# A change to a kernel

A Trainium2 kernel in raw Bass. Each change is traced through the code before it is run; then its result is given, and at the end why.

## The inputs

From the reference program:

~~~python
D_MODEL = 1024
BATCH = 1
SEQ = 256
DEPTH = 1
GRID_W = 64
CTX_LEN = 256
D_MIX = D_MODEL
CONV_CH = D_MIX // 2
CONV_WIDTH = 31
N_HEADS = 8
HEAD_DIM = (D_MIX - CONV_CH) // N_HEADS
ATTN_W = N_HEADS * HEAD_DIM
NA_ROWS = 8
NA_COLS = 16
QB_W = 16
KB_W = 32
N_EXPERTS = 16
D_EXPERT = 2048
EC_FACTOR = 2
N_MOD = 6
EPS = 1e-6
NEG_INF = -1e30
W_IN_COLS = 2 * CONV_CH + 3 * ATTN_W
DEPTH_2 = 2
CHUNK = 64
Q_BLOCK = 128
N_A_LAYERS = DEPTH_2 // 2
N_B_LAYERS = DEPTH_2 - N_A_LAYERS
NEG = -1e30
A_HEADS = 16
A_HEAD_DIM = D_MODEL // A_HEADS
IDX_HEADS = 8
IDX_DIM = 64
TOPK_MAX = 256
A_IN_COLS = A_HEADS * A_HEAD_DIM + 2 * A_HEAD_DIM + IDX_HEADS * IDX_DIM + IDX_DIM + IDX_HEADS
N_BUCKETS = 32
MAX_DISTANCE = 128
B_HEADS = 16
QK_NOPE = 64
QK_ROPE = 32
QK_DIM = QK_NOPE + QK_ROPE
V_DIM = 64
KV_LORA = 256
Q_LORA = 384
ROPE_THETA = 10000.0
D_FF = 4 * D_MODEL
_drawn_inputs = setup_inputs
def setup_inputs(seed=0):
    out = dict(first_inputs(seed))
    for name, value in second_inputs(seed + 1).items():
        if name != "x":
            out[name + "_2"] = value
    return out
def setup_inputs(seed=0):
    import zlib
    import numpy as np
    out = dict(_drawn_inputs(seed))
    spreads = {}
    factors = {'norm_mix_g': 3.491,
     'conv_b': 2.843,
     'conv_ln_g': 3.9,
     'conv_ln_b': 3.824,
     'rpb': 5.154,
     'norm_ffn_g': 2.805,
     'a_q_norm_2': 8.0,
     'a_k_norm_2': 8.0,
     'kv_norm_2': 8.0,
     'kv_lora_norm_2': 8.0,
     'k_norm_2': 8.0,
     'b_attn_norm_2': 8.0,
     'b_q_lora_norm_2': 8.0,
     'b_q_norm_2': 8.0}
    for name, (base, spread) in spreads.items():
        noise = np.random.default_rng([zlib.crc32(name.encode()), seed]).standard_normal(out[name].shape)
        drawn = base * np.exp(spread * noise) if base else spread * noise
        out[name] = jnp.asarray(drawn.astype(out[name].dtype))
    for name, factor in factors.items():
        out[name] = (out[name] * factor).astype(out[name].dtype)
    return out
~~~

## The kernel

This version passes the check below. Parts that the changes do not touch are left out, as marked.

~~~python
from contextlib import ExitStack
import numpy as np
import concourse.bass as bass
from concourse import mybir
F32 = mybir.dt.float32
F32R = mybir.dt.float32r
ALU = mybir.AluOpType
ACT = mybir.ActivationFunctionType
AX = mybir.AxisListType.X
P = 128
T = 256
NT = T // P
D = 1024
KD = D // P
# ... lines 15 to 17 left out
GRID_W = 64
# ... lines 19 to 21 left out
NA_HEADS = 8
NA_ROWS, NA_COLS = 8, 16
HD = 64
RPB_R, RPB_C = 2 * NA_ROWS - 1, 2 * NA_COLS - 1
L_CTX = 256
N_EXP = 16
# ... lines 28 to 37 left out
QK_NOPE, QK_ROPE, QK_DIM = 64, 32, 96
KV_LORA, Q_LORA = 256, 384
D_FF = 4 * D
SLOTS = 6
SLOT = 4096
RAW = SLOTS // 2
EARLY = SLOTS - 2
FC = 512
N_FC = D_FF // FC
C_ID, C_TRI, C_ONE, C_IOTA, C_COL, C_COS, C_SIN, C_REV, C_CHR, C_FOLD, C_END = (
# ... lines 48 to 50 left out
V_CB, V_LG, V_LB, V_KVL, V_QL, V_AQ, V_AK, V_KN, V_QN, V_END = 72, 76, 80, 84, 86, 89, 90, 91, 92, 93
def constants():
# ... lines 53 to 61 left out
    first = np.clip(qc - NA_COLS // 2, 0, GRID_W - NA_COLS)
# ... lines 63 to 84 left out
class Banks:
    def __init__(self, full, free, chunk_used):
        self.full, self.free, self.chunk_used = full, free, chunk_used
        self.fills, self.signals, self.at, self.last, self.marks = [0] * 8, [0] * 8, {}, 7, {}
    def add(self, name, chunk=None, among=range(8)):
# ... lines 90 to 92 left out
        self.last = b
# ... lines 94 to 100 left out
    def filled(self, name):
        b, _, n, chunk = self.at[name]
        return (self.full[b], n) if chunk is None else (self.chunk_used, chunk + 1)
    def fill_sem(self, name):
        return self.full[self.at[name][0]]
    def drain_sem(self, name):
        return self.free[self.at[name][0]]
    def wait_free(self, eng, name):
        b, n, _, _ = self.at[name]
        if n:
            eng.wait_ge(self.free[b], n)
    def wait_all_free(self, eng, mark, among=range(8)):
# ... lines 113 to 117 left out
        self.eng, self.sem, self.n, self.turn = eng, sem, 0, 0
# ... lines 119 to 126 left out
def two_blocks(nc, I, out, rel_scratch):
    ctx = ExitStack()
    with ctx:
        def sb(name, shape, dtype=F32, scope=ctx):
            return scope.enter_context(nc.sbuf_tensor(name, shape, dtype))
        sems = {}
        def sem(name):
            if name not in sems:
                sems[name] = ctx.enter_context(nc.semaphore(name))
            return sems[name]
        REGIONS = {"ring": [SLOTS, SLOT], "xn": [NT, D], "feat": [4096], "big": [6144], "mid": [4096], "low": [4096],
                   "prob": [2048]}
        with ExitStack() as overlay:
            ring, xn, feat, big, mid, low, prob = (sb(n, [P] + w, scope=overlay) for n, w in REGIONS.items())
# ... lines 141 to 144 left out
        vT = sb("vT", [P, V_END])
# ... lines 146 to 157 left out
        def cut(region, at, *shape):
            n = int(np.prod(shape))
            v = region[:, at:at + n]
            if len(shape) == 2:
                v = v.rearrange("p (a b) -> p a b", a=shape[0])
            if len(shape) == 3:
                v = v.rearrange("p (a b c) -> p a b c", a=shape[0], b=shape[1])
            return v
# ... lines 166 to 169 left out
        ident, tri, ones, reverse, chkmask_r = (con[:, c:c + P] for c in (C_ID, C_TRI, C_ONE, C_REV, C_CHR))
        fold4 = con[:, C_FOLD:C_FOLD + N_EXP]
        iota, colmask = con[:, C_IOTA:C_IOTA + CAP], con[:, C_COL:C_COL + GRID_W]
        eps, warm = stat(1), stat(1)
# ... lines 174 to 178 left out
        mixT = cut(feat, 0, KD, T)
        bias = cut(big, 0, NT, NA_HEADS, T)
# ... lines 181 to 187 left out
        qT1 = cut(xnf, 0, 4, T)
        kT1 = cut(mid, 0, 4, 512)
        v1 = cut(mid, 2048, 4, 512)
# ... lines 191 to 196 stand in the diff
        pT = [cut(prob, 512 * i, 4, P) for i in range(4)]
        tmp = low[:, 1536:2048]
        G, Gw, gfin = cut(big, 4096, NT, 512), cut(big, 5120, NT, 512), cut(prob, 0, D)
        sgx, xsT, hid, hidT = low[:, 1536:2048], cut(low, 2048, KD, CAP), low[:, 2304:2816], cut(low, 2816, 4, P)
# ... lines 201 to 203 left out
        lgT_sb, wr_shift = low[:, 3328:3584], cut(low, 3072, KD, N_EXP)
# ... lines 205 to 236 left out
        def chunk(src):
            chunks.append(src)
            return len(chunks) - 1
        def mod_chunk(r, kp):
            return chunk(w_mod[2 * P * kp:2 * P * (kp + 1), 2048 * r:2048 * (r + 1)].rearrange("(k p) n -> p k n", p=P))
# ... lines 242 to 251 stand in the diff
        PER_EXP = 12
        chunks += [None] * (PER_EXP * N_EXP)
# ... lines 254 to 267 left out
        def mlp_src(layer, c, down):
            if down:
# ... lines 270 to 275 stand in the diff
        EXTRAS = len(extra) + 1
        RING = (4, 5, 2, 3, 0, 1)
        FIRST_SLOTS = RING[0:4] + (X_MID, X_BIG) + RING[4:6] + (X_FEAT, X_SPARE) + RING[0:2]
        def ring_at(n):
            if n >= FIRST_SPLIT:
                n = FIRST_SPLIT + (n - FIRST_SPLIT) % RAW
# ... lines 282 to 288 stand in the diff
        def high_slot(n):
            return EARLY + early_split.index(n) % 2 if n < FIRST_EXP else RING[(ring_at(n) + RAW) % SLOTS]
# ... lines 291 to 300 left out
        def held(n, k):
            return place(n).rearrange("p (k n) -> p k n", k=k)
# ... lines 303 to 321 left out
        banks = Banks([sem(f"bank_full{b}") for b in range(8)], [sem(f"bank_free{b}") for b in range(8)], chunk_used)
        def group(*names, chunk=None, among=range(8)):
            for i, name in enumerate(names):
                banks.add(name, chunk if i == len(names) - 1 else None, among)
# ... lines 326 to 329 left out
        lower = range(4)
        group("a0", "a1", chunk=proj["a"], among=lower)
        group(*(f"cT{i}" for i in range(4)), among=range(4, 8))
        group("g0", among=lower)
        group("g1", chunk=proj["g"], among=lower)
        group("mod1", among=[6], chunk=mods[1, 3])
# ... lines 336 to 373 stand in the diff
        group(*(f"hT{i}" for i in range(4)), among=range(6))
        for i in range(2):
            group(f"pa{i}0", f"pa{i}1", chunk=pa_c[i])
# ... lines 377 to 381 left out
        group("qiT0", "qiT1", "wi", "kiT", "kT", "ix0", "ix1", "ix2", "ix3", "ix4", "ix5",
              among=[b for b in unscored if b != held_back])
# ... lines 384 to 432 left out
        def hi_out(name):
            return sem("hi_out"), in_parts.index(name) + 1
        def tile_step(i):
            return i // 8, P * (i // 8 + 1), 2
        def na_pair(j):
            return j // 4, j % 4
        def drained(name):
            b, n, _, _ = banks.at[name]
            return banks.free[b], n + 1
        def bk(name):
            return bank[banks.bank(name)]
# ... lines 444 to 451 left out
        ln_st, ln_mv, ln_sd, ln_r = stat(2 * 6), stat(2 * 2), stat(2), stat(2)
# ... lines 453 to 455 left out
        logits, shift = stat(NT * N_EXP).rearrange("p (t e) -> p t e", t=NT), stat(N_EXP)
        hs, qs = ([stat(NT * HEADS) for _ in range(3)] for _ in range(2))
        wis = stat(NT * IDX_HEADS).rearrange("p (t h) -> p t h", t=NT)
        at_m, at_s, at_r = (stat(8).rearrange("p (b h) -> p b h", b=4) for _ in range(3))
# ... lines 460 to 462 left out
        def _(sp):
# ... lines 464 to 474 left out
            sp.dma_start(a_rows[0], chunks[n][:, 0:4, :]).then_inc(sem("a_first"), 16)
            stream(mods[0, 3], chunks[mods[0, 3]])
# ... lines 477 to 483 stand in the diff
                    w = I["w_gate" if i < 4 else "w_up"][0, e, 2 * P * (i % 4):2 * P * (i % 4 + 1), :]
                else:
                    w = I["w_down"][0, e, 4 * P * (i - 8):4 * P * (i - 7), :]
                return w.rearrange("(p k) n -> p k n", p=P)
            for i in range(PER_EXP):
                if slot(FIRST_EXP + i) in (X_MID, X_BIG):
                    sp.wait_ge(*banks.filled(f"naO{N_NA - 1}"))
                if slot(FIRST_EXP + i) == X_FEAT:
                    sp.wait_ge(chunk_used, wo1[1] + 1)
# ... lines 493 to 523 left out
        def _(pool):
# ... lines 525 to 529 left out
            def weights_low(n):
                width = width_of(n)
                pool.wait_ge(sem("w_high"), split_no(n) + 1)
                pool.tensor_tensor(low_part(n, width), loaded(n, width), high(n, width).bitcast(F32), ALU.subtract)\
                    .then_inc(sem("w_low_in"), 1)
            rpb = I["rpb"]
            def bias_rows(t, h0, n, dst):
                for odd in range(2):
                    qr = 2 * t + odd
                    p0 = GRID_W * (1 - odd)
                    src = bass.AP(rpb.tensor, (h0 * RPB_R + NA_ROWS - 1 - qr) * RPB_C + NA_COLS - GRID_W,
                                  [[1, GRID_W], [RPB_R * RPB_C, n], [1, SPAN]])
                    pool.dma_start(dst[p0:p0 + GRID_W, :].rearrange("p (h c) -> p h c", c=SPAN), src).then_inc(sem("ld_bias"), 16)
            def a_parts(half):
                return [half_of(v(proj["a"], SLOT), half) for v in (low_part, loaded, high)]
# ... lines 545 to 557 stand in the diff
            pool.wait_ge(sem("xf"), 2 * NT)
            pool.wait_ge(sem("rel_saved"), 16)
            pool.dma_start(strips, bass.AP(rel_scratch.tensor, 0, [[1, P], [REL, HEADS], [1, 384]]))\
                .then_inc(sem("ld_strips"), 16)
            pool.memset(low[:, 3072:3840], 0.0).then_inc(sem("pad_cleared"), 1)
# ... lines 563 to 586 left out
            def split_both(n):
# ... lines 588 to 591 left out
                for part in range(8):
                    cs = slice(width * part, width * (part + 1))
                    pool.tensor_copy(high(n, 8 * width)[:, cs], loaded(n, 8 * width)[:, cs]).then_inc(sem("w_high_pool"), 1)
                    pool.wait_ge(sem("w_high_pool"), 8 * wo3.index(n) + part + 1)
# ... lines 596 to 606 left out
        def _(act):
# ... lines 608 to 650 left out
            act.wait_ge(sem("eps"), 1)
# ... lines 652 to 655 left out
            def weights_high(n, b=0, part=0, of=1, gain=None):
# ... lines 657 to 665 left out
                else:
                    for k in range(KD):
                        last = act.activation(split_as(n, KD, width // KD)[0][:, k, :], held_as(n, chunks[n])[:, k, :], ACT.Copy,
                                              scale=vT[:, gain + k:gain + k + 1])
# ... lines 670 to 672 left out
            def inputs_high(who, name):
                for i in range(4):
# ... lines 675 to 677 left out
                    for k in (2 * i, 2 * i + 1):
                        last = act.activation(hx[who][0][:, k, :], bk(f"{name}{i}")[:, (k % 2) * T:(k % 2 + 1) * T], ACT.Identity,
                                              bias=mvec(0, who, k), scale=A1[:, who, k:k + 1])
# ... lines 681 to 685 left out
            for half in range(2):
                act.wait_ge(*(loads(proj["a"]) if half else (sem("a_first"), 16)))
# ... lines 688 to 696 left out
            for dst, src in ((kn_bc, I["k_norm_2"].rearrange("(a d) -> a d", a=1)), (qn_bc, I["b_q_norm_2"])):
                act.dma_start(dst[:, :], src[:, QK_NOPE:].to_broadcast([P, QK_ROPE])).then_inc(sem("ld_kn"), 16)
# ... lines 699 to 705 left out
            for i in range(2):
                act.wait_ge(*banks.filled(f"q{i}"))
                act.activation(qT1[:, 2 * i:2 * i + 2, :].rearrange("p a (t b) -> p (a t) b", t=NT)[:, :, ::-1],
# ... lines 709 to 725 stand in the diff
                        act.wait_ge(sem("na_max"), 2 * j + h + 1)
                        act.activation(na_p[2 * (j % 2) + h], bk(f"naS{j}{h}")[:, :], ACT.Exp, bias=at_m[:, j % 4, h:h + 1],
# ... lines 728 to 737 stand in the diff
                    for h in range(2):
# ... lines 739 to 746 stand in the diff
                    _, n, heads = tile_step(i)
                    act.wait_ge(sem(pre + "_max"), i + 1)
                    for h in range(heads):
# ... lines 750 to 753 left out
                def high_out(j):
                    rows, tokens = pair_rows(j)
                    act.wait_ge(*banks.filled(f"{pre}X{j}"))
                    act.activation(parts_out[0][:, rows, tokens],
                                   bk(f"{pre}X{j}")[:, 0:T].rearrange("p (a b) -> p a b", a=2), ACT.Copy).then_inc(sem(pre + "_hi"), 1)
                exp(0)
                for i in range(N_AT):
# ... lines 761 to 764 left out
                    act.activation(pT[i % 4][:, 0:n, :], bk(f"{pre}T{i}")[:, 0:n * P].rearrange("p (a b) -> p a b", a=n),
                                   ACT.Copy).then_inc(banks.drain_sem(f"{pre}T{i}"), 1)
                    if i >= 3 and i % 2:
                        high_out((i - 3) // 2)
                    if between:
# ... lines 770 to 781 stand in the diff
                    if v is None:
                        last = act.activation(dst[0][:, 2 * i:2 * i + 2, :],
                                              bk(f"{name}{i}")[:, :].rearrange("p (a b) -> p a b", a=2), ACT.Copy)
                    else:
                        for k in (2 * i, 2 * i + 1):
                            last = act.activation(dst[0][:, k, :], bk(f"{name}{i}")[:, (k % 2) * T:(k % 2 + 1) * T], ACT.Copy,
                                                  scale=vT[:, v + k:v + k + 1])
# ... lines 789 to 813 left out
            for i in (1, 3):
                act.wait_ge(*banks.filled(f"x2T{i}"))
                act.activation(xT2[:, 2 * i:2 * i + 2, :], bk(f"x2T{i}")[:, :].rearrange("p (a b) -> p a b", a=2),
                               ACT.Copy).then_inc(banks.drain_sem(f"x2T{i}"), 1)
# ... lines 818 to 823 left out
            with act.Fori(0, N_EXP) as e:
                act.wait_ge(chunk_used, e * PER_EXP + FIRST_EXP + 4)
                act.activation(sgx, GATE[:, :], ACT.Silu).then_inc(sem("ex_silu"), 1)
            warm_root()
            ss, rs, _ = norms["rf"]
            for t in range(NT):
                act.wait_ge(sem("ex_sum"), NT * (N_EXP - 1) + t + 1)
# ... lines 831 to 889 left out
            def queries_out(pair):
                for i in pair:
                    act.wait_ge(*banks.filled(f"q2T{i}"))
                    act.activation(qT2[:, 2 * i:2 * i + 2, :], bk(f"q2T{i}")[:, :].rearrange("p (a b) -> p a b", a=2), ACT.Copy,
                                   scale=vT[:, V_AQ:V_AQ + 1]).then_inc(banks.drain_sem(f"q2T{i}"), 1)
# ... lines 895 to 981 left out
        def _(pe):
            def need(n, turn=0):
                full, count = loads(n)
                pe.wait_ge(full, count + turn)
            def used(ins):
                ins.then_inc(chunk_used, 1)
            def end(ins, name):
                ins.then_inc(chunk_used if banks.at[name][3] is not None else banks.fill_sem(name), 1)
# ... lines 990 to 1034 left out
            def mod_products(r, kp):
                n = mods[r, kp]
                need(n)
                if kp == 0:
                    banks.wait_free(pe, f"mod{r}")
                for kk in range(2):
                    k = 2 * kp + kk
                    for j in range(4):
                        last = pe.matmul(bk(f"mod{r}")[32 * j:32 * j + 32, :], sc[:, k, :],
                                         held(n, 2)[:, kk, 512 * j:512 * j + 512], start=(k == 0), stop=(k == KD - 1))
                used(last)
            def mod_turn(r):
                pe.wait_ge(*drained(f"mod{r}"))
                banks.wait_free(pe, f"modT{r}")
                for c in range(4):
                    last = pe.transpose(bk(f"modT{r}")[:, c * P:(c + 1) * P], modrow[r][:, c * P:(c + 1) * P], ident)
                end(last, f"modT{r}")
# ... lines 1052 to 1090 left out
            def conv_turn():
                pe.wait_ge(sem("conv_tap"), 4 * TAPS)
                for t in range(NT):
                    banks.wait_free(pe, f"yc{t}")
# ... lines 1095 to 1100 stand in the diff
                if name != "v":
                    feature_major(name, proj[name], hx if name == "k" else hx[0:1])
                else:
                    need_split(proj["v"])
# ... lines 1105 to 1111 stand in the diff
                    mod_products(1, "gqkv".index(name))
            def mod_broadcast(i):
                n = (4, 5, 10, 11)[i]
                j = n % 4
# ... lines 1116 to 1159 stand in the diff
                    scores(i)
                def turn_out(j):
# ... lines 1162 to 1171 left out
                for i in range(N_AT + 2):
# ... lines 1173 to 1181 left out
                    if 0 < i <= N_AT:
# ... lines 1183 to 1189 left out
                        end(last, f"{pre}O{i - 1}")
                    if i >= 3 and i % 2:
                        turn_out((i - 3) // 2)
# ... lines 1193 to 1238 stand in the diff
                                 skip_group_check=True)
            turn_tokens(x, "x2T", half_ready=lambda t, d: (sem("x1"), 2 * t + d + 1))
# ... lines 1241 to 1333 left out
            def project(i, tiles=range(NT)):
# ... lines 1335 to 1337 left out
                for t in tiles:
                    first = i == 0 and t == 0
# ... lines 1340 to 1527 left out
        def _(dve):
            link = Link(dve, sem("dve_order"))
            def split(ap, a):
                return ap.rearrange("p (a b) -> p a b", a=a)
# ... lines 1532 to 1554 left out
            def weights_low(n, turn=0, part=0, of=1):
                width = width_of(n)
                cs = slice(width * part // of, width * (part + 1) // of)
                if part == 0:
                    dve.wait_ge(sem("w_high"), high_no(n) + 1 + turn)
                last = dve.tensor_tensor(low_part(n, width)[:, cs], loaded(n, width)[:, cs], high(n, width)[:, cs].bitcast(F32),
                                         ALU.subtract)
                if part == of - 1:
                    last.then_inc(sem("w_low"), 1)
            dve.memset(eps, EPS).then_inc(sem("eps"), 1)
# ... lines 1565 to 1569 left out
            dve.tensor_copy(vT[:, V_MIX:], bk("vT")[:, V_MIX:V_END]).then_inc(banks.drain_sem("vT"), 1)
# ... lines 1571 to 1577 left out
            def mod_row(r):
                dve.wait_ge(*banks.filled(f"mod{r}"))
                dve.wait_ge(sem("ld_brow"), 64)
                dve.tensor_tensor(modrow[r], bk(f"mod{r}")[:, :], bias_row[r], ALU.add)\
                    .then_inc(banks.drain_sem(f"mod{r}"), 1)
            def mod_columns(r):
                dve.wait_ge(*banks.filled(f"modT{r}"))
                src = bk(f"modT{r}")[:, :].rearrange("p (c j g) -> p c j g", c=4, j=4)[:, :, :, 0:2]
                dve.tensor_copy(modT[:, r, :, :, :], src).then_inc(banks.drain_sem(f"modT{r}"), 1)
# ... lines 1587 to 1658 left out
            def broadcast_row(i):
                dve.wait_ge(*banks.filled(f"bc{i}"))
                rows = slice(0, P) if i < 2 else slice(64 * (i - 2), 64 * (i - 1))
                dst = g1bc[:, 512 * i:512 * (i + 1)] if i < 2 else g2y[rows, :]
                dve.tensor_copy(dst, bk(f"bc{i}")[rows, :]).then_inc(banks.drain_sem(f"bc{i}"), 1)
            def conv_moments():
# ... lines 1665 to 1670 left out
                last.then_inc(sem("ln_var"), 1)
            def conv_normed():
                dve.wait_ge(sem("ln_sd"), 1)
# ... lines 1674 to 1680 left out
            dve.wait_ge(chunk_used, proj["g"] + 1)
            for t, h0, n, held_rows in bias_at:
                windows = bass.AP(held_rows.tensor, held_rows.offset, [held_rows.ap[0], [SPAN, n], [RPB_C, rows_of], [1, GRID_W]])
# ... lines 1684 to 1689 stand in the diff
                def maximum(j, h):
                    t, c = na_pair(j)
                    s = bk(f"naS{j}{h}")
# ... lines 1693 to 1719 stand in the diff
                    s = split(bk(f"{pre}S{i}")[:, 0:2 * n], 2)
                    dve.wait_ge(*banks.filled(f"{pre}S{i}"))
# ... lines 1722 to 1728 left out
                def output(i):
                    dve.wait_ge(*drained(f"{pre}S{i}"))
                    link(dve.reciprocal(at_r[:, i % 4, :], at_s[:, i % 4, :]))
                    dve.wait_ge(*banks.filled(f"{pre}O{i}"))
                    first = HD * head_at(i, 0)
                    dve.tensor_tensor(split(token_out[:, i // 8, first:first + 2 * HD], 2), split(bk(f"{pre}O{i}")[:, 0:2 * HD], 2),
                                      at_r[:, i % 4, :].unsqueeze(2).to_broadcast([P, 2, HD]), ALU.mult)                        .then_inc(banks.drain_sem(f"{pre}O{i}"), 1)
# ... lines 1736 to 1742 left out
                for i in range(N_AT):
# ... lines 1744 to 1749 left out
                    if between:
                        between(i)
                output(N_AT - 1)
# ... lines 1753 to 1770 stand in the diff
            for j in range(2):
                n = 6 + j
                last = dve.tensor_copy(B2[:, 4 * j:4 * j + 4], modT[:, n // 4, :, n % 4, 0])
            link(last)
# ... lines 1775 to 1780 stand in the diff
            for t in range(NT):
                for n in range(2):
                    dve.wait_ge(*banks.filled(f"wo{t}{n}"))
                    dve.tensor_tensor(tmp, bk(f"wo{t}{n}")[:, :], g1bc[:, 512 * n:512 * n + 512], ALU.mult)\
                        .then_inc(banks.drain_sem(f"wo{t}{n}"), 1)
                    dve.wait_ge(*drained(f"wo{t}{n}"))
# ... lines 1787 to 1793 stand in the diff
                    if (t, n) == (1, 0):
                        normed("r2", xn, x, D, 0).then_inc(sem("r2_xn"), 1)
            for i in (0, 2):
                dve.wait_ge(*banks.filled(f"x2T{i}"))
                dve.tensor_copy(xT2[:, 2 * i:2 * i + 2, :], split(bk(f"x2T{i}")[:, :], 2)).then_inc(banks.drain_sem(f"x2T{i}"), 1)
# ... lines 1799 to 1803 left out
            dve.wait_ge(*drained("shift"))
# ... lines 1805 to 1813 left out
            dve.tensor_tensor(aff, aff, lg_r.unsqueeze(2).to_broadcast([P, NT, N_EXP]), ALU.mult).then_inc(sem("aff"), 1)
# ... lines 1815 to 1821 left out
            dve.tensor_copy(affT, bk("affT")[0:N_EXP, 0:T]).then_inc(banks.drain_sem("affT"), 1)
# ... lines 1823 to 1833 left out
            dve.tensor_copy(mk, split(bk("mkT")[:, 0:NT * N_EXP], NT)).then_inc(banks.drain_sem("mkT"), 1)
            dve.wait_ge(*drained("mkT"))
            dve.wait_ge(*banks.filled("pos"))
            dve.tensor_tensor(posm, split(bk("pos")[:, 0:NT * N_EXP], NT), mk, ALU.mult).then_inc(banks.drain_sem("pos"), 1)
            dve.wait_ge(*drained("pos"))
            link(dve.scalar_tensor_tensor(out=posm, in0=posm, scalar=-1.0, in1=mk, op0=ALU.add, op1=ALU.add))
            for t in range(NT):
                dve.tensor_tensor(split(G[:, t, :], N_EXP), iota.unsqueeze(1).to_broadcast([P, N_EXP, CAP]),
                                  posm[:, t, :].unsqueeze(2).to_broadcast([P, N_EXP, CAP]), ALU.is_equal).then_inc(sem("slots"), 1)
# ... lines 1843 to 2116 left out
            last.then_inc(sem("k3"), 1)
# ... lines 2118 to 2183 left out
~~~

## The check

Each version is built for the chip and then run in the instruction-level simulator with its race detector on. The run must end, and the outputs must be finite and agree with the reference within bounds. A version can fail by a data race, a semaphore race, a deadlock, NaN or inf, wrong values, a read of memory that it has not written, or a refusal by the build. The simulator fills memory that was never written with NaN and refuses most reads of bytes that still belong to an earlier tile. The race detector takes semaphore waits and drains, with what follows from them, as order. Queue order serves between TensorE's matmuls and transposes, except in the row-tile case below; on another engine it does not order a compute instruction's write after an earlier compute instruction's read, whatever the distance. It also counts as data races, when nothing orders them, two engines on one PSUM bank and 32-partition quadrant, reads included; two matmuls from different row tiles of one tiling mode into one bank and quadrant; and two Pool instructions in which different Q7 cores both read or both write the same 16 partitions, the cores being counted from each operand's start partition. A wait on an engine's compute instruction covers its earlier compute instructions. Most reads of SBUF or PSUM bytes last written under another tensor's name are refused, padding included.

## Change 1, to the kernel above

~~~diff
--- before.py
+++ after.py
@@ -191,6 +191,7 @@
         browf = brow[:, :, :].rearrange("p a b -> p (a b)")
         pexp = [browf[:, 512 * i:512 * i + 512] for i in range(3)]
         na_p = [pexp[0], pexp[2], xnf[:, 1024:1536], pexp[1]]
+        na_tok = cut(low, 0, NT, 512)
         SPAN = (T // GRID_W - 1) * RPB_C + GRID_W
         bias_at = [(0, 0, NA_HEADS, prob[:, 512:512 + NA_HEADS * SPAN]), (1, 0, 4, xnf[:, 1024:1024 + 4 * SPAN]),
                    (1, 4, 4, low[:, 2048:2048 + 4 * SPAN])]
@@ -242,10 +243,13 @@
         mods = {(0, kp): mod_chunk(0, kp) for kp in range(4)}
         proj = {}
         for i, name in enumerate("agqkv"):
+            if name == "v":
+                for r, kp in ((1, 3), (2, 0), (2, 1)):
+                    mods[r, kp] = mod_chunk(r, kp)
             proj[name] = chunk(cols(w_in, 512 * i, 512 * (i + 1)))
-            if i:
+            if name in "gqk":
                 mods[1, i - 1] = mod_chunk(1, i - 1)
-        for kp in range(4):
+        for kp in (2, 3):
             mods[2, kp] = mod_chunk(2, kp)
         wo1 = [chunk(cols(w_out, 512 * n, 512 * (n + 1))) for n in range(2)]
         FIRST_EXP = len(chunks)
@@ -270,6 +274,9 @@
                 return I["mlp_w_down_2"][layer, bass.ds(c * FC, FC), :].rearrange("(k p) n -> p k n", p=P)
             return I["mlp_w_up_2"][layer, :, bass.ds(c * FC, FC)].rearrange("(k p) n -> p k n", p=P)
         early_split = list(proj.values())
+        early_slots = {proj["a"]: 0, mods[1, 0]: 1, proj["q"]: 2, mods[1, 1]: 3, proj["k"]: 0, mods[1, 2]: 1, mods[1, 3]: 3,
+                       mods[2, 0]: 0, mods[2, 1]: 1, proj["v"]: 2, mods[2, 2]: 5, mods[2, 3]: 3, wo1[0]: 0, wo1[1]: 1}
+        early_slots.update((mods[0, kp], kp) for kp in range(4))
         extra = (mid, big[:, 0:SLOT], feat)
         X_MID, X_BIG, X_FEAT = range(SLOTS, SLOTS + len(extra))
         X_SPARE = SLOTS + len(extra)
@@ -282,7 +289,7 @@
             return n - FIRST_EXP - EXTRAS
         def slot(n):
             if n < FIRST_EXP:
-                return X_BIG if n == proj["g"] else (n - (n > proj["g"])) % EARLY
+                return X_BIG if n == proj["g"] else early_slots[n]
             if n < FIRST_EXP + PER_EXP:
                 return FIRST_SLOTS[n - FIRST_EXP]
             return RING[ring_at(n) % SLOTS]
@@ -336,38 +343,38 @@
         group("q0", "q1", chunk=proj["q"], among=lower)
         group("k0", "k1", "k2", "k3", chunk=proj["k"], among=lower)
         V_ORDER = (2, 3, 0, 1)
-        group(*(f"v{i}" for i in V_ORDER[0:3]), among=lower)
-        group("yc0", "yc1", among=[4, 5])
-        group(f"v{V_ORDER[3]}", chunk=proj["v"], among=lower)
+        for b, i in enumerate(V_ORDER):
+            if i == V_ORDER[3]:
+                group("yc0", "yc1", among=[4, 5])
+            group(f"v{i}", chunk=proj["v"] if i == V_ORDER[3] else None, among=[b])
         N_AT = 16
         N_NA = NT * NA_HEADS // 2
-        MODS_AT = (1, 3, 5)
-        TURN1, ROW0, ROW1, LAST_TURN = 0, 1, 2, 7
         group("mod2", among=[7], chunk=mods[2, 3])
         def na_score_groups(j):
             for h in range(2):
                 group(f"naS{j}{h}", among=[2 * (j % 2) + h])
         na_score_groups(0)
         na_score_groups(1)
-        for j in range(N_NA + 1):
-            if j < N_NA:
-                for h in range(2):
-                    group(f"naT{j}{h}", among=[4 + h])
-            if j:
-                group(f"naO{j - 1}", among=[4])
+        group("modT1", among=[6])
+        for j in range(N_NA):
+            for h in range(2):
+                group(f"naT{j}{h}", among=[4 + h])
             if j + 2 < N_NA:
                 na_score_groups(j + 2)
-            for name, b in {TURN1: [("modT1", 6)], ROW0: [("bc0", 6)], ROW1: [("bc1", 6)],
-                            LAST_TURN: [("modT2", 6), ("bc2", 7), ("bc3", 0)]}.get(j, ()):
-                group(name, among=[b])
-        group("yT0", "yT1")
+            group(f"naO{j}", among=[6])
+        group("modT2", among=[7])
+        for j in range(N_NA):
+            group(f"naX{j}", among=[7])
+        group("yT0", "yT1", among=[4, 5])
         def out_groups(name, cs):
             for n in range(2):
                 group(f"{name}0{n}")
             for n in range(2):
                 group(f"{name}1{n}", chunk=cs[n])
-        group("shift")
-        out_groups("wo", wo1)
+        for name, b in (("wo00", 0), ("wo01", 1), ("bc0", 2), ("bc1", 3), ("shift", 4), ("bc2", 5), ("bc3", 2)):
+            group(name, among=[b])
+        for n in range(2):
+            group(f"wo1{n}", chunk=wo1[n], among=[6 + n])
         banks.mark("sums")
         group(*(f"x2T{i}" for i in range(4)), "lgT", "lg", "ab2", "affT", "mkT", "pos", among=range(4))
         banks.mark("experts")
@@ -477,7 +484,9 @@
             sp.dma_start(a_rows[1], chunks[n][:, 4:8, :]).then_inc(slot_full[slot(n)], 16)
             sp.dma_start(ctxt, I["ctx"][0].rearrange("(t p) d -> p t d", p=P)).then_inc(sem("ld_ctx"), 16)
             sp.dma_start(con[:, C_TRI:C_END], I["constants"][:, C_TRI:C_END]).then_inc(sem("ld_con"), 16)
-            for n in range(proj["a"] + 1, FIRST_EXP):
+            early = [n for n in range(proj["a"] + 1, FIRST_EXP) if n != proj["v"]]
+            early.insert(early.index(mods[1, 3]), proj["v"])
+            for n in early:
                 stream(n, chunks[n])
             def expert_src(e, i):
                 if i < 8:
@@ -545,13 +554,12 @@
             pool.wait_ge(sem("w_high"), 1)
             low_a, raw_a, high_a = a_parts(1)
             pool.tensor_tensor(low_a, raw_a, high_a.bitcast(F32), ALU.subtract).then_inc(sem("w_low_in"), 1)
-            for name in "gqk":
+            for name in "gqkv":
                 weights_low(proj[name])
             pool.wait_ge(sem("rc_root"), NT)
             pool.wait_ge(*drained("a1"))
             for part in bias_at:
                 bias_rows(*part)
-            weights_low(proj["v"])
             pool.wait_ge(*banks.filled("lgT"))
             gf = I["norm_final_g"].rearrange("(a d) -> a d", a=1)
             pool.dma_start(gfin, gf.to_broadcast([P, D])).then_inc(sem("ld_gfin"), 16)
@@ -709,17 +717,18 @@
                                bk(f"q{i}")[:, :].rearrange("p (a b) -> p a b", a=4), ACT.Copy, scale=HD ** -0.5).then_inc(banks.drain_sem(f"q{i}"), 1)
             weights_high(proj["v"])
             act.wait_ge(sem("rel_saved"), 16)
-            for dst, name, order in ((kT1, "k", range(4)), (v1, "v", V_ORDER)):
-                if name == "v":
-                    act.wait_ge(sem("ln_var"), 1)
-                    act.activation(ln_sd, ln_mv.rearrange("p (t a) -> p t a", t=2)[:, :, 1], ACT.Sqrt, bias=eps)\
-                        .then_inc(sem("ln_sd"), 1)
-                for i in order:
-                    act.wait_ge(*banks.filled(f"{name}{i}"))
-                    if name == "v":
-                        act.wait_ge(*banks.filled("v3"))
-                    act.activation(dst[:, i, :], bk(f"{name}{i}")[:, :], ACT.Copy)\
-                        .then_inc(banks.drain_sem(f"{name}{i}"), 1)
+            def local_out(dst, name, i):
+                act.wait_ge(*banks.filled(f"{name}{i}"))
+                act.activation(dst[:, i, :], bk(f"{name}{i}")[:, :], ACT.Copy).then_inc(banks.drain_sem(f"{name}{i}"), 1)
+            for i in range(4):
+                local_out(kT1, "k", i)
+            act.wait_ge(*banks.filled("v3"))
+            for i in V_ORDER[0:3]:
+                local_out(v1, "v", i)
+            act.wait_ge(sem("ln_var"), 1)
+            act.activation(ln_sd, ln_mv.rearrange("p (t a) -> p t a", t=2)[:, :, 1], ACT.Sqrt, bias=eps)\
+                .then_inc(sem("ln_sd"), 1)
+            link(act.activation(warm, eps, ACT.Exp))
             def attend_local():
                 def exps(j):
                     for h in range(2):
@@ -728,10 +737,11 @@
                                        accum_out=at_s[:, j % 4, h:h + 1]).then_inc(banks.drain_sem(f"naS{j}{h}"), 1)
                 def output(j):
                     t, c = na_pair(j)
-                    act.wait_ge(*banks.filled(f"naO{j}"))
-                    act.activation(mixT[:, 4 + c, t * P:(t + 1) * P][:, ::-1], bk(f"naO{j}")[:, 0:P], ACT.Copy)\
-                        .then_inc(banks.drain_sem(f"naO{j}"), 1)
+                    act.wait_ge(*banks.filled(f"naX{j}"))
+                    act.activation(mixT[:, 4 + c, t * P:(t + 1) * P], bk(f"naX{j}")[:, 0:P], ACT.Copy)\
+                        .then_inc(banks.drain_sem(f"naX{j}"), 1)
                 exps(0)
+                local_out(v1, "v", V_ORDER[3])
                 for j in range(N_NA):
                     if j + 1 < N_NA:
                         exps(j + 1)
@@ -739,8 +749,15 @@
                         act.wait_ge(*banks.filled(f"naT{j}{h}"))
                         act.activation(pT[2 * (j % 2) + h], bk(f"naT{j}{h}")[:, :].rearrange("p (a b) -> p a b", a=4),
                                        ACT.Copy).then_inc(banks.drain_sem(f"naT{j}{h}"), 1)
-                    if j:
-                        output(j - 1)
+                    if j >= 2:
+                        output(j - 2)
+                output(N_NA - 2)
+                for i in range(2):
+                    act.wait_ge(*banks.filled(f"yT{i}"))
+                    for m in (2 * i, 2 * i + 1):
+                        last = act.activation(mixT[:, m, :], bk(f"yT{i}")[:, (m % 2) * T:(m % 2 + 1) * T], ACT.Silu,
+                                              bias=vT[:, V_LB + m:V_LB + m + 1], scale=vT[:, V_LG + m:V_LG + m + 1])
+                    last.then_inc(banks.drain_sem(f"yT{i}"), 1)
                 output(N_NA - 1)
             def attend_pairs(pre, parts_out, between=None, scale=None):
                 def exp(i):
@@ -770,12 +787,6 @@
                         between(i)
                 high_out(7)
             attend_local()
-            for i in range(2):
-                act.wait_ge(*banks.filled(f"yT{i}"))
-                for m in (2 * i, 2 * i + 1):
-                    last = act.activation(mixT[:, m, :], bk(f"yT{i}")[:, (m % 2) * T:(m % 2 + 1) * T], ACT.Silu,
-                                          bias=vT[:, V_LB + m:V_LB + m + 1], scale=vT[:, V_LG + m:V_LG + m + 1])
-                last.then_inc(banks.drain_sem(f"yT{i}"), 1)
             def parts_high(name, dst, n=4, v=None):
                 for i in range(n):
                     act.wait_ge(*banks.filled(f"{name}{i}"))
@@ -1095,6 +1106,17 @@
                     for m in range(4):
                         last = pe.transpose(bk(f"yc{t}")[:, m * P:(m + 1) * P], acc[:, m, t * P:(t + 1) * P], ident)
                     end(last, f"yc{t}")
+            def local_scores(j):
+                t, c = na_pair(j)
+                if j == 0:
+                    pe.wait_ge(*drained("q1"))
+                    pe.wait_ge(*drained("k3"))
+                for h in range(2):
+                    banks.wait_free(pe, f"naS{j}{h}")
+                for h in range(2):
+                    p0 = HD * h
+                    end(pe.matmul(bk(f"naS{j}{h}")[:, :], qT1[p0:p0 + HD, c, t * P:(t + 1) * P], kT1[p0:p0 + HD, c, :],
+                                  start=True, stop=True), f"naS{j}{h}")
             for name in "agqkv":
                 if name == "k":
                     pe.wait_ge(*drained("cT3"))
@@ -1105,7 +1127,13 @@
                     for i in V_ORDER:
                         if i == V_ORDER[3]:
                             conv_turn()
+                            local_scores(0)
+                            mod_products(2, 1)
                         token_major_split(f"v{i}", hx[i // 2], split_as(proj["v"], KD, 512), (i % 2) * P, 512)
+                        if i == V_ORDER[0]:
+                            mod_products(1, 3)
+                        if i == V_ORDER[1]:
+                            mod_products(2, 0)
                 if name == "a":
                     turn_tokens(ctxt, "cT", ready="rc_xn")
                 elif name != "v":
@@ -1116,44 +1144,43 @@
                 banks.wait_free(pe, f"bc{i}")
                 end(pe.matmul(bk(f"bc{i}")[:, :], ones[32 * j:32 * j + 1, :], modrow[n // 4][32 * j:32 * j + 1, :],
                               start=True, stop=True), f"bc{i}")
-            def attend_local(between):
-                def scores(j):
-                    t, c = na_pair(j)
-                    for h in range(2):
-                        banks.wait_free(pe, f"naS{j}{h}")
-                    for h in range(2):
-                        p0 = HD * h
-                        end(pe.matmul(bk(f"naS{j}{h}")[:, :], qT1[p0:p0 + HD, c, t * P:(t + 1) * P], kT1[p0:p0 + HD, c, :],
-                                      start=True, stop=True), f"naS{j}{h}")
+            def local_turn(j):
+                t, c = na_pair(j)
+                pe.wait_ge(*drained(f"naO{j}"))
+                banks.wait_free(pe, f"naX{j}")
+                end(pe.transpose(bk(f"naX{j}")[:, 0:P], na_tok[:, t, P * c:P * (c + 1)], reverse), f"naX{j}")
+            def attend_local():
                 def outputs(j):
                     t, c = na_pair(j)
+                    banks.wait_free(pe, f"naO{j}")
                     for h in range(2):
                         pe.wait_ge(*drained(f"naT{j}{h}"))
-                    banks.wait_free(pe, f"naO{j}")
-                    for b in range(4):
-                        for h in range(2):
-                            n = HD * (2 * c + h)
-                            last = pe.matmul(bk(f"naO{j}")[HD * h:HD * (h + 1), 0:P], v1[:, b, n:n + HD], pT[2 * (j % 2) + h][:, b, :],
+                        n = HD * (2 * c + h)
+                        for b in range(4):
+                            last = pe.matmul(bk(f"naO{j}")[:, HD * h:HD * (h + 1)], pT[2 * (j % 2) + h][:, b, :], v1[:, b, n:n + HD],
                                              start=(b == 0), stop=(b == 3))
                     end(last, f"naO{j}")
-                scores(0)
-                scores(1)
-                mod_products(1, 3)
-                mod_products(2, 0)
+                mod_products(2, 2)
+                local_scores(1)
+                mod_products(2, 3)
+                mod_turn(1)
                 for j in range(N_NA + 1):
                     if j < N_NA:
                         for h in range(2):
-                            pe.wait_ge(sem("na_probs"), 2 * j + h + 1)
+                            pe.wait_ge(*drained(f"naS{j}{h}"))
                             banks.wait_free(pe, f"naT{j}{h}")
                             for b in range(4):
                                 last = pe.transpose(bk(f"naT{j}{h}")[:, b * P:(b + 1) * P],
                                                     na_p[2 * (j % 2) + h][:, b * P:(b + 1) * P], ident)
                             end(last, f"naT{j}{h}")
+                    if j + 2 < N_NA:
+                        local_scores(j + 2)
                     if j:
                         outputs(j - 1)
-                    if j + 2 < N_NA:
-                        scores(j + 2)
-                    between(j)
+                    if j == 1:
+                        mod_turn(2)
+                    if j >= 2:
+                        local_turn(j - 2)
             def attend_pairs(pre, scores, outputs, token_out, order, between=None):
                 def score_group(i):
                     banks.wait_free(pe, f"{pre}S{i}")
@@ -1193,46 +1220,42 @@
                     if between:
                         between(i)
             pe.wait_ge(sem("ld_con"), 16)
-            pe.wait_ge(*drained("q1"))
-            pe.wait_ge(*drained("k3"))
-            pe.wait_ge(*drained("v3"))
-            def na_between(j):
-                if j == TURN1:
-                    mod_turn(1)
-                if j in MODS_AT:
-                    mod_products(2, 1 + MODS_AT.index(j))
-                if j == ROW0:
-                    mod_broadcast(0)
-                if j == ROW1:
-                    mod_broadcast(1)
-                if j == LAST_TURN:
-                    mod_turn(2)
-                    mod_broadcast(2)
-                    mod_broadcast(3)
-            attend_local(na_between)
+            attend_local()
             pe.wait_ge(*drained("yc0"))
             pe.wait_ge(*drained("yc1"))
             turn_tokens(ytm, "yT", 2)
-            pe.wait_ge(*drained(f"naO{N_NA - 1}"))
-            for c in wo1:
-                need(c)
-            for ks in ((4, 5, 6, 7), (0, 1, 2, 3)):
-                if ks[0] == 0:
-                    pe.wait_ge(sem("wr_shift"), 1)
-                    banks.wait_free(pe, "shift")
-                    end(pe.matmul(bk("shift")[:, 0:KD * N_EXP], ones, wr_shift.rearrange("p k e -> p (k e)"), start=True, stop=True),
-                        "shift")
-                    pe.wait_ge(*drained("yT1"))
-                for t in range(NT):
-                    for n, c in enumerate(wo1):
-                        name = f"wo{t}{n}"
-                        if ks[0]:
-                            banks.wait_free(pe, name)
-                        for k in ks:
-                            last = pe.matmul(bk(name)[:, :], mixT[:, k, t * P:(t + 1) * P], held(c, KD)[:, k, :],
-                                             start=(k == 4), stop=(k == 3))
-                        if ks[0] == 0:
-                            end(last, name)
+            def mix_out(t, n, ks, first):
+                name = f"wo{t}{n}"
+                if first:
+                    banks.wait_free(pe, name)
+                for i, k in enumerate(ks):
+                    last = pe.matmul(bk(name)[:, :], mixT[:, k, t * P:(t + 1) * P], held(wo1[n], KD)[:, k, :],
+                                     start=(first and i == 0), stop=(not first and i == 3))
+                if not first:
+                    end(last, name)
+            heads, taps = (4, 5, 6, 7), (0, 1, 2, 3)
+            pe.wait_ge(*drained("naX3"))
+            need(wo1[0])
+            mix_out(0, 0, heads, True)
+            local_turn(N_NA - 1)
+            need(wo1[1])
+            mix_out(0, 1, heads, True)
+            mod_broadcast(0)
+            mod_broadcast(1)
+            for i in range(2):
+                pe.wait_ge(*drained(f"yT{i}"))
+            for n in range(2):
+                mix_out(0, n, taps, False)
+            pe.wait_ge(sem("wr_shift"), 1)
+            banks.wait_free(pe, "shift")
+            end(pe.matmul(bk("shift")[:, 0:KD * N_EXP], ones, wr_shift.rearrange("p k e -> p (k e)"), start=True, stop=True), "shift")
+            mod_broadcast(2)
+            mod_broadcast(3)
+            for n in range(2):
+                mix_out(1, n, taps, True)
+            pe.wait_ge(*drained(f"naX{N_NA - 1}"))
+            for n in range(2):
+                mix_out(1, n, heads, False)
             def sum_begin(t, d):
                 banks.wait_all_free(pe, "sums", [4 + 2 * t + d])
                 return pe.matmul(SUM[2 * t + d][:, :], ident, x[:, t, 512 * d:512 * d + 512], start=True, stop=False,
@@ -1684,6 +1707,7 @@
                 last = dve.tensor_tensor(bias[:, t, h0:h0 + n, :].rearrange("p h (r c) -> p h r c", c=GRID_W), windows,
                                          colmask.unsqueeze(1).unsqueeze(1).to_broadcast([P, n, rows_of, GRID_W]), ALU.add)
             link(last)
+            mod_row(1)
             conv_moments()
             conv_normed()
             def attend_local(between):
@@ -1693,27 +1717,25 @@
                     dve.wait_ge(*banks.filled(f"naS{j}{h}"))
                     link(dve.tensor_tensor(s[:, 0:T], s[:, 0:T], bias[:, t, 2 * c + h, :], ALU.add))
                     dve.tensor_reduce(at_m[:, j % 4, h:h + 1], s[:, :], AX, ALU.max, negate=True).then_inc(sem("na_max"), 1)
-                def probabilities(j, h):
-                    dve.wait_ge(*drained(f"naS{j}{h}"))
-                    r, p = at_r[:, j % 4, h:h + 1], na_p[2 * (j % 2) + h]
-                    link(dve.reciprocal(r, at_s[:, j % 4, h:h + 1]))
-                    dve.tensor_scalar(p, p, r, None, ALU.mult).then_inc(sem("na_probs"), 1)
-                for h in range(2):
-                    maximum(0, h)
-                for j in range(N_NA):
-                    if j == 0:
-                        maximum(1, 0)
-                        probabilities(0, 0)
-                        probabilities(0, 1)
-                        mod_row(1)
-                        maximum(1, 1)
-                    else:
-                        for h in range(2):
-                            if j + 1 < N_NA:
-                                maximum(j + 1, h)
-                        for h in range(2):
-                            probabilities(j, h)
+                def output(j):
+                    t, c = na_pair(j)
+                    for h in range(2):
+                        dve.wait_ge(*drained(f"naS{j}{h}"))
+                    link(dve.reciprocal(at_r[:, j % 4, :], at_s[:, j % 4, :]))
+                    dve.wait_ge(*banks.filled(f"naO{j}"))
+                    dve.tensor_tensor(split(na_tok[:, t, P * c:P * (c + 1)], 2), split(bk(f"naO{j}")[:, 0:P], 2),
+                                      at_r[:, j % 4, :].unsqueeze(2).to_broadcast([P, 2, HD]), ALU.mult)\
+                        .then_inc(banks.drain_sem(f"naO{j}"), 1)
+                for j in range(2):
+                    for h in range(2):
+                        maximum(j, h)
+                for j in range(N_NA + 1):
                     between(j)
+                    for h in range(2):
+                        if j + 2 < N_NA:
+                            maximum(j + 2, h)
+                    if j:
+                        output(j - 1)
             def attend_pairs(pre, add_biases, token_out, parts_out, between=None, scales=None):
                 def maxima(i):
                     _, n, _ = tile_step(i)
@@ -1753,18 +1775,12 @@
                 low_out(6)
                 low_out(7)
             def na_between(j):
-                if j == TURN1 + 1:
+                if j == 0:
                     mod_columns(1)
-                if j == ROW0 + 1:
-                    broadcast_row(0)
-                if j == ROW1 + 1:
-                    broadcast_row(1)
-                if j == MODS_AT[2] + 1:
                     mod_row(2)
+                if j == 2:
+                    mod_columns(2)
             attend_local(na_between)
-            mod_columns(2)
-            broadcast_row(2)
-            broadcast_row(3)
             for name in ("modT1", "modT2"):
                 dve.wait_ge(*drained(name))
             scale_vector(A2[:, :], 4, 0, V_FFN)
@@ -1775,6 +1791,8 @@
             dve.wait_ge(sem("ld_wr"), 16)
             dve.tensor_tensor(wr_shift, wr[:, :, :], B2[:, :].unsqueeze(2).to_broadcast([P, KD, N_EXP]), ALU.mult)\
                 .then_inc(sem("wr_shift"), 1)
+            broadcast_row(0)
+            broadcast_row(1)
             dve.wait_ge(chunk_used, mods[2, 3] + 1)
             dve.tensor_tensor(sc[:, :, 0:N_EXP], wr[:, :, :], A2[:, :].unsqueeze(2).to_broadcast([P, KD, N_EXP]), ALU.mult)\
                 .then_inc(sem("wr_gained"), 1)
@@ -1787,7 +1805,10 @@
                     xs = x[:, t, 512 * n:512 * n + 512]
                     dve.tensor_tensor(xs, xs, tmp, ALU.add).then_inc(sem("x1"), 1)
                     dve.wait_ge(sem("x1"), 2 * t + n + 1)
-                    if (t, n) == (0, 0):
+                    if (t, n) == (0, 1):
+                        broadcast_row(2)
+                        broadcast_row(3)
+                    if (t, n) == (0, 1):
                         dve.wait_ge(*banks.filled("shift"))
                         dve.tensor_reduce(shift, bk("shift")[:, 0:KD * N_EXP].rearrange("p (k e) -> p e k", k=KD), AX, ALU.add)\
                             .then_inc(banks.drain_sem("shift"), 1)
~~~

### Trace

1. The hunks in order.
- Adds `na_tok` = low[0:1024].
- Renumbers chunks: mods(1,3), (2,0), (2,1) become 11 to 13, `v` 14, mods(2,2), (2,3) 15 and 16, `wo1` 17 and 18.
- Adds the table `early_slots`, with mods(2,2) in slot 5.
- Regroups banks: v on 0 to 3, `modT1` and `naO` on 6, `modT2` and `naX` on 7, yT on 4 and 5, then wo, bc and shift.
- SP streams `v` before mods(1,3).
- Pool makes the low part of `v` before the bias DMAs.
- ACT splits the v copies, adds a warm Exp, drains `naX`, and moves the yT activations.
- PE moves scores(0) and the mod products forward, makes token-major outputs, adds `local_turn` and `mix_out`.
- DVE moves `mod_row(1)`, normalises `naO` instead of the probabilities, and moves `mod_row(2)`, `mod_columns(2)`, the four `broadcast_row` calls and the shift reduction.

2. Does the use order still match chunk numbers, since `filled` may mean `(chunk_used, chunk + 1)`? PE uses k=9, (1,2)=10, then v2, (1,3)=11, v3, (2,0)=12, v0, conv_turn, scores(0), (2,1)=13, v1 with chunk 14, (2,2)=15, (2,3)=16. At the end `mix_out(1, 0, heads, False)` gives 17 and `mix_out(1, 1, ...)` gives 18. The orders agree.

3. Slots. Slot 0: mods(0,0), a, k, (2,0), wo0. Slot 1: (0,1), (1,0), (1,2), (2,1), wo1. Slot 2: (0,2), q, v. Slot 3: (0,3), (1,1), (1,3), (2,3). Streaming v early keeps each slot's own order. Slot 5 is the high slot of k (`EARLY + 3 % 2`), so the load of (2,2) must follow k's products; v's high part is in slot 4. The wait inside `stream` is left out, so this stays unresolved.

4. Pool now waits for v's high part before issuing bias rows. Can that close a cycle? ACT's `weights_high(proj["v"])` follows the q drains and precedes the naS work. The printed waits there need no bias. No cycle shows. The place of `low_part` is left out.

5. Layout. `pT[:, b, :]` is keys by queries and `v1[:, b, n:n+64]` keys by channels, so `naO` is queries by channels, [128,64] per head. Head 0 finishes all four b before head 1 starts. By the Trainium skill's PSUM page, `first_mm` clears bits and not data, so head 0 keeps its columns. `at_r` is one value per query partition, hence the division after the product is right. `transpose(..., reverse)` gives in.T @ reverse, which undoes the reversed queries of `qT1`; the `[:, ::-1]` on the mixT copy was removed with it. Values agree.

6. First trips. Scores(0) use banks 0 and 1 after v2 and v3 drain. ACT drains those before waiting on `ln_var`. DVE then takes maximum(0), ACT exps(0), then v1, whose drain frees bank 3 for scores(1). PE meanwhile fills v1 without needing exps(0). DVE's maximum(1) gets its scores, and `mod_turn(1)` needs only `mod_row(1)`, issued before `conv_moments`. No cycle.

7. Middle trip j=3. PE waits naS3 drained, transposes, scores(5), outputs(2) into bank 6 after naO1 drained, then `local_turn(1)`. DVE at trip 3 takes maximum(5), then output(2). ACT takes exps(4), naT3, output(1). naO1 was drained in DVE trip 2, which needed naO1 from PE trip 2. It closes. In trip 1 PE issues `mod_turn(2)`; DVE drains it in trip 2 before naX0 on bank 7 must be free.

8. Last trips. PE j=8 makes naO7 and naX6. ACT leaves the loop after output(5), then does output(6), yT0, yT1, output(7). PE fills yT before `local_turn(7)`, so ACT does not block it. wo10 and wo11 wait for naO7 and naX7 to drain; bc3 on bank 2 waits for bc0. Banks 4 and 5 pass yT to shift and bc2. No deadlock or bank conflict appears.

9. Reused SBUF. exps(j+1) writes the na_p pair last read by the transposes naT(j-1), whose fill ACT has awaited. `at_r[:, j % 4]` is rewritten after naS(j) drained, which followed `na_max` for j, issued after output(j-4) on DVE. Those close. Earlier users of low[0:1024], and the places of `modrow`, are left out.

10. `g1bc`. Earlier, rows 0 and 1 were copied during attention, many waits before use. Now DVE issues, in order: wr_shift; `broadcast_row(0)`, writing g1bc[:, 0:512] and incrementing bank 2's free semaphore; `broadcast_row(1)`; `wait_ge(chunk_used, mods[2, 3] + 1)`; the sc multiply; `wait_ge(*banks.filled("wo00"))`; then `tensor_tensor(tmp, bk("wo00")[:, :], g1bc[:, 0:512], ALU.mult)`. Which wait says the bc0 copy has completed?

11. Test each. The wait inside `broadcast_row(1)` is for bc1's fill; PE issues bc0 and bc1 back to back on banks 2 and 3 with no wait on bc0's drain. `chunk_used` 17 is reached before the attention loop. The fill of wo00 follows ACT's yT drains and the taps; those ACT instructions await only PE. PE's first wait on bc0's drain is `wait_free` for bc3, issued after wo00 and wo01 have ended. DVE itself has no `drained("bc0")` wait and no `link`. So nothing orders the copy before the read at (t,n)=(0,0).

12. At (0,1) the second half closes: `wait_ge(*drained("wo00"))` and the `x1` wait cover the earlier DVE copies. Only the first trip is exposed.

13. Does queue order serve? The Trainium skill's VectorE page says the DRAIN does not make a same-engine read-after-write safe, although it measured one intervening DVE op as removing the stale read. Two ops intervene here, so values on silicon may well be right. A detector that takes semaphore waits and drains as order has none here. The kernel also waits on modT2's drain after two intervening copies in the old version, consistent with distance not being relied on.

14. Shift and g2y. The shift reduction moves to (0,1); PE has issued shift before bc2, bc3 and the t=1 products, and it needs only `wr_shift` and yT0. `broadcast_row(2)` and `(3)` meet bc2 and bc3 without a cycle.

15. Weighing. The arithmetic, bank order and handshakes close. The unordered write and read of g1bc[:, 0:512] on VectorE is present on every schedule and is the first fault that printed lines support. The doubt is whether the detector lets two intervening instructions order a read after a write, plus the hidden waits for slot 5 and low[0:1024]. The forecast is a data race at the first `wo00` multiply.

Verdict before the run: it fails with a data race (chance of passing: 38 in 100).

### Result

The version failed with a data race.

~~~text
RaceCondition: Single-core race (core 0)
READ(low) without proper synchronization with prior op WRITE(low) which is DVE instruction #241, but this READ is only synchronized with DVE instructions through #239.
Prior Instruction I-6353 : DVE TensorCopy wait:S[bank_full2]>=8 out=[dt.float32@low_set:[[4096, 128], [1, 512]]] in=[dt.float32@bank2_set:[[512, 128], [1, 512]]]  update:S[bank_free2]++1
Current Instruction I-6359 : DVE TensorTensor wait:S[bank_full0]>=11 out=[dt.float32@low_set+1536:[[4096, 128], [1, 512]]] in=[dt.float32@bank0_set:[[512, 128], [1, 512]], dt.float32@low_set:[[4096, 128], [1, 512]]] op=AluOpType.mult  update:S[bank_free0]++1
~~~

## Trying a fix

Steps 10 and 11 found this: DVE #241, I-6353, is the `bc0` copy into `g1bc` at `low_set` offset 0, and I-6359 is the first `wo00` multiply, synchronized only through #239. A wait on `bc1`'s drain supplies the order and covers both copies.

~~~diff
--- before.py
+++ after.py
@@ -1794,4 +1794,5 @@
             broadcast_row(0)
             broadcast_row(1)
+            dve.wait_ge(*drained("bc1"))
             dve.wait_ge(chunk_used, mods[2, 3] + 1)
             dve.tensor_tensor(sc[:, :, 0:N_EXP], wr[:, :, :], A2[:, :].unsqueeze(2).to_broadcast([P, KD, N_EXP]), ALU.mult)\
~~~

The `bc1` copy comes after the `bc0` copy on DVE, so its drain covers both before any read of `g1bc`. It needs only PE's `bc1` product, issued earlier without a wait on later DVE work, so no cycle arises. Bank 3 gets its next group only after that drain. The remaining risk is a fault that this one hid: the readers of `g2y` or the expert load into slot 5, whose waits are left out. Chance of passing: 80 in 100.

The patched version passed the check.

The run confirms that the reported fault is gone in the simulator; the patched version was not run on a chip. The patch cures it: DVE now awaits its own copies. It also orders both copies before the `sc` multiply, which the fault did not require. A wait on `bc0`'s drain directly before the `wo` loop would do as well. The change is otherwise kept whole.

## Why change 1 failed

The rule comes from the message: a read on VectorE needs synchronization with the earlier write even when VectorE made that write.

The old kernel has the same multiply. There `broadcast_row(0)` and `(1)` ran during attention, and the later `drained(name)` wait for `modT2` covered them.

On a chip, the VectorE page says that the DRAIN does not make a same-engine read-after-write safe, but measured one intervening DVE op as removing the stale read. Two intervene here, so these values would probably be right. The checker does not credit that distance. The chip was not run.

The trace in hindsight. The forecast before the first run was right. Steps 10 and 11 decided it, and the message prints the pair that they name. Step 13's count of two intervening instructions stands, and the message settles that the checker does not accept them. Steps 3, 4 and 9 left doubts on unprinted lines: slot 5's load after k, the place of `low_part`, earlier users of `low`, and the places of `modrow`. The patched version passes without touching them, which settles them for the simulator only. The trace named no second fault.

To carry over. When a VectorE write is moved past the wait that ordered it before a later VectorE reader, check that some wait or explicit drain still between the two covers the write's own completion; a wait on work of another engine that awaited neither that write nor a later VectorE compute instruction, directly or through other engines, does not.
